# A change to a kernel

A Trainium2 kernel in raw Bass. Each change is traced through the code before it is run; then its result is given, and at the end why.

## The inputs

From the reference program:

~~~python
D_MODEL = 2048
BATCH = 1
SEQ = 256
DEPTH = 1
DEC_BATCH = 8
DEC_SEQ = 8
PAST_LEN = 256
PAGE_SIZE = 128
F32 = jnp.float32
N_META = 16
RMS_EPS = 1e-6
M_H = 4
M_DK = 128
M_DV = 256
M_CHUNK = 64
F_BIAS_INIT = 3.0
A_H = 8
A_DH = 128
IDX_H = 16
IDX_D = 64
TOPK_MAX = 256
Q_BLOCK = 128
REL_BUCKETS = 32
REL_MAX_DIST = 128
PEER_H = 8
PEER_DQ = 256
N_KEYS = 128
N_EXPERTS = N_KEYS * N_KEYS
PEER_TOPK = 16
PEER_BLOCK = 128
IN_SPLITS = (M_H * M_DK, M_H * M_DK, M_H * M_DV, M_H * M_DV, M_H, M_H,
             A_H * A_DH, A_H * A_DH, A_H * A_DH, IDX_H * IDX_D, IDX_D, IDX_H)
P_IN = sum(IN_SPLITS)
MIX = M_H * M_DV + A_H * A_DH
kernel_name = 'mlstm_dsa_peer_hybrid_step'
_drawn_inputs = setup_inputs
def setup_inputs(seed: int = 0) -> dict:
    key = jax.random.key(seed)
    ks = jax.random.split(key, 24)
    n_pages = PAST_LEN // PAGE_SIZE
    n_used = DEC_BATCH * n_pages
    n_pool = n_used + max(1, n_used // 4)
    def nrm(k, shape, s):
        return jax.random.normal(k, shape, F32) * s
    page_table = jax.random.permutation(ks[8], n_pool)[:n_used].reshape(DEC_BATCH, n_pages).astype(jnp.int32)
    return {
        'x_prompt': nrm(ks[0], (BATCH, SEQ, D_MODEL), 1.0),
        'x_sample': nrm(ks[1], (DEC_BATCH, DEC_SEQ, D_MODEL), 1.0),
        'cache_k': nrm(ks[2], (DEPTH, n_pool, PAGE_SIZE, A_H, A_DH), 1.0),
        'cache_v': nrm(ks[3], (DEPTH, n_pool, PAGE_SIZE, A_H, A_DH), 1.0),
        'cache_kidx': nrm(ks[4], (DEPTH, n_pool, PAGE_SIZE, IDX_D), 1.0),
        'state_C': nrm(ks[5], (DEPTH, DEC_BATCH, M_H, M_DK, M_DV), 0.1),
        'state_n': nrm(ks[6], (DEPTH, DEC_BATCH, M_H, M_DK), 0.1),
        'state_m': nrm(ks[7], (DEPTH, DEC_BATCH, M_H), 1.0),
        'page_table': page_table,
        'meta_tokens': nrm(ks[9], (N_META, D_MODEL), 1.0),
        'rel_bias': nrm(ks[10], (REL_BUCKETS, A_H), 0.5),
        'final_norm_g': 1.0 + nrm(ks[11], (D_MODEL,), 0.02),
        'norm1_g': 1.0 + nrm(ks[12], (DEPTH, D_MODEL), 0.02),
        'w_in': nrm(ks[13], (DEPTH, D_MODEL, P_IN), D_MODEL ** -0.5),
        'b_i': nrm(ks[14], (DEPTH, M_H), 0.1),
        'b_f': F_BIAS_INIT + nrm(ks[15], (DEPTH, M_H), 0.1),
        'mh_norm_g': 1.0 + nrm(ks[16], (DEPTH, M_H * M_DV), 0.02),
        'w_out': nrm(ks[17], (DEPTH, MIX, D_MODEL), MIX ** -0.5),
        'norm2_g': 1.0 + nrm(ks[18], (DEPTH, D_MODEL), 0.02),
        'peer_wq': nrm(ks[19], (DEPTH, D_MODEL, PEER_H * PEER_DQ), D_MODEL ** -0.5),
        'peer_k1': nrm(ks[20], (DEPTH, PEER_H, N_KEYS, PEER_DQ // 2), (PEER_DQ // 2) ** -0.5),
        'peer_k2': nrm(ks[21], (DEPTH, PEER_H, N_KEYS, PEER_DQ // 2), (PEER_DQ // 2) ** -0.5),
        'peer_u': nrm(ks[22], (DEPTH, N_EXPERTS, D_MODEL), D_MODEL ** -0.5),
        'peer_v': nrm(ks[23], (DEPTH, N_EXPERTS, D_MODEL), PEER_H ** -0.5),
    }
def setup_inputs(seed=0):
    import zlib
    import numpy as np
    out = dict(_drawn_inputs(seed))
    spreads = {}
    factors = {'final_norm_g': 8.423, 'b_f': 8.0, 'mh_norm_g': 3.107, 'norm2_g': 3.274}
    for name, (base, spread) in spreads.items():
        noise = np.random.default_rng([zlib.crc32(name.encode()), seed]).standard_normal(out[name].shape)
        drawn = base * np.exp(spread * noise) if base else spread * noise
        out[name] = __import__('jax').numpy.asarray(drawn.astype(out[name].dtype))
    for name, factor in factors.items():
        out[name] = (out[name] * factor).astype(out[name].dtype)
    return out
~~~

## The kernel

This version passes the check below. Parts that the changes do not touch are left out, as marked.

~~~python
from contextlib import ExitStack
import numpy as np
import concourse.bass as bass
from concourse import mybir
ALU = mybir.AluOpType
ACT = mybir.ActivationFunctionType
F32 = mybir.dt.float32
I32 = mybir.dt.int32
U32 = mybir.dt.uint32
FR = mybir.dt.float32r
AX_X = mybir.AxisListType.X
P = 128
D = 2048
KC = D // P
META, SEQ, SB, ST = 16, 256, 8, 8
TP = META + SEQ
TS = SB * ST
T = TP + TS
N = SEQ + TS
MH, DK, DV = 4, 128, 256
# ... lines 21 to 30 left out
PH, PK = 8, 16
# ... lines 32 to 53 left out
NG, ND, NW, NF, NH = 4, 4, 6, 7, 4
NQ = 3
HELD = (KC - 2, KC - 1)
RING = KC - len(HELD)
# ... lines 58 to 67 left out
SM = 100
IROWS = MH + IH
def bucket_of(rel):
# ... lines 71 to 73 left out
    scale = np.float32(np.log(128 / half))
    large = half + (np.log(nf / np.float32(half)).astype(np.float32) / scale * np.float32(BUCKETS - half)).astype(np.int32)
# ... lines 76 to 103 left out
    at, packed, col = {}, [], 0
    for name, a in out.items():
        at[name] = (col, a.shape)
# ... lines 107 to 109 left out
def plan_jobs():
# ... lines 111 to 113 left out
    early = [(key, n % 8) for n, key in enumerate(jobs)] + [(("gcols",), 4), (("bias", 0), 5), (("bias", 1), 6)] + [(("bt", h), 4 + h % 4) for h in range(AH)]
# ... lines 115 to 133 left out
    jobs = early + [(key, n % 8) for n, key in enumerate(jobs)]
    lane = 0
    for q in range(SB + 2):
        for key, at_ in (("sL", q), ("sP", q - 1)):
            if 0 <= at_ < SB:
                jobs.append(((key, at_), lane % 6))
# ... lines 140 to 151 left out
    for n, (key, b) in enumerate(jobs):
# ... lines 153 to 155 left out
def build(nc, a, o, consts, const_at):
# ... lines 157 to 159 left out
    def at(name, offset, shape, dt=F32):
        return nc.alloc_sbuf_tensor_at(name, shape, dt, offset=base + offset, align_bytes=4)
    def sem(name):
        return ctx.enter_context(nc.semaphore(name))
    UV_DR = a["peer_uv"]
    ROUNDS = [PH * PK, PH * PK, PH * PK // 2]
    FIRST = [0, PH * PK, 2 * PH * PK]
    TOTAL = sum(ROUNDS)
    COLS = [P, P, TS]
    def tile_of(r):
        t = 0 if r < FIRST[1] else 1 if r < FIRST[2] else 2
        return t, r - FIRST[t]
    APART = tuple(range(3, PH * PK - 4, 4))
    def sums_by(r):
        return r + 1 - sum(1 for n in APART if n <= r)
    def row_used(eng, r):
        if r in APART:
            eng.wait_ge(S["apart_done"], APART.index(r) + 1)
        else:
            eng.wait_ge(S["acc_done"], sums_by(r))
# ... lines 180 to 182 left out
        part, k = n // KC, n % KC
# ... lines 184 to 191 left out
    def tail_sync(sp, out):
        def full_rows(w, part, rows_=range(KC)):
# ... lines 194 to 198 left out
        def weight_rows(w, part):
            for f, k in ((f, k) for f in range(2) for k in range(KC)):
# ... lines 201 to 203 left out
                last = r - NW - 2 * RING
                if r < NW:
                    full_read(sp, 2 * KC - 1)
                elif last < 0:
                    sp.wait_ge(S["wk_used"], 2 * (KC - 1) + r - NW + 1)
                elif last % KC == KC - 1:
                    take(sp, ("wq", 2, 2 * (last // KC) + 1))
                else:
                    sp.wait_ge(S["wk_used"], 2 * (KC - 1) + 2 * RING + last - last // KC + 1)
                sp.dma_start(wk[r % NW][:], w[P * k:P * k + P, HD * f:HD * f + HD]).then_inc(wk_in[r % NW], 16)
        def broadcast(dst, src, done):
            sp.dma_start(dst[:], bass.AP(tensor=src.tensor, offset=src.offset, ap=[[0, P], [1, D]])).then_inc(S[done], 16)
        sp.wait_ge(S["qpad_done"], SB)
        full_rows(a["w_out"][0], 0, range(1))
        sp.wait_ge(S["knew_done"], SB)
        full_rows(a["w_out"][0], 0, range(1, 3))
        take(sp, ("sL", SB - 1))
        full_rows(a["w_out"][0], 0, range(3, 6))
        xp, xs = a["x_prompt"][0], a["x_sample"].rearrange("b t d -> (b t) d")
        yp, ys = o["y_prompt"][0], o["y_sample"].rearrange("b t d -> (b t) d")
        take(sp, ("sP", SB - 1))
        full_rows(a["w_out"][0], 0, range(6, KC // 2))
        evacuated(sp, ("sT2",))
        sp.dma_start(h1[0][:], xp[0:P]).then_inc(S["xr_in"], 16)
        full_rows(a["w_out"][0], 0, range(KC // 2, KC))
        broadcast(g2, a["norm2_g"][0], "g2_in")
        full_rows(a["peer_wq"][0], 1, range(KC // 2))
        sp.dma_start(kT12[:], a["keys"].rearrange("d (n k) -> d n k", n=2 * PH)).then_inc(S["keys_in"], 16)
        full_rows(a["peer_wq"][0], 1, range(KC // 2, KC))
        take(sp, ("wq", 0, 3))
        sp.dma_start(h1[1][:], xp[P:2 * P]).then_inc(S["xr_in"], 16)
        for n in range(2):
            sp.dma_start(h1[2][TS * n:TS * n + TS, :], xs).then_inc(S["xr_in"], 16)
        weight_rows(a["w_out"][0], 2)
        weight_rows(a["peer_wq"][0], 3)
        broadcast(gf, a["final_norm_g"], "gf_in")
# ... lines 240 to 249 stand in the diff
            w = COLS[t]
            if r in APART:
                return
            if j == 0:
                if t == 0:
                    banks_idle(pe, ("pS", 0, 3), range(4, 8))
                elif t == 1:
                    banks_idle(pe, ("pS", 2, 3), range(4))
                elif t == 2:
                    pe.wait_ge(S["y_done"], 1)
            if t and j == 0:
                for d in range(4):
                    pe.matmul(accs[t][d][0:w, :], ident[:, 0:w], h1[t][:, 512 * d:512 * d + 512], start=True, stop=False, skip_group_check=True)
# ... lines 263 to 268 stand in the diff
                    pe.matmul(accs[t][d][0:w, :], ident[:, 0:w], h1[t][:, 512 * d:512 * d + 512], start=False, stop=False, skip_group_check=True)
# ... lines 270 to 276 stand in the diff
            for c in range(AH // 2):
                mm = flip(b[:, c * P:(c + 1) * P], outS[:, c * DH:(c + 1) * DH], P)
            close(mm)
        def query(t, q, what):
            b = open_bank((what, t, q))
            evacuated(pe, (("wq" if what == "qt" else "qt"), t, q))
            for n in range(4):
                part = slice((4 * q + n) * P, (4 * q + n + 1) * P)
                if what == "qt":
                    mm = flip(b[:, n * P:(n + 1) * P], qqn[t][:, part], P)
                else:
                    mm = pe.matmul(b[:, n * P:(n + 1) * P], x2T[t][:, 4 * q + n, :], kT12[:, 4 * q + n, :], start=True, stop=True)
            close(mm)
        def first_query(k):
            if k == KC - 4:
                query(0, 0, "qt")
            elif k == KC - 3:
                pe.wait_ge(S["keys_in"], 16)
                query(0, 0, "pS")
            elif k == KC - 2:
                query(0, 1, "qt")
        def product(part, lhs, beside):
            key = ("wo", "wq")[part % 2]
            if part < 2:
# ... lines 301 to 303 left out
                def cell(k, d):
                    n = KC * part + k
                    pe.wait_ge(S["wk_lo"], n + 1)
                    cols = slice(512 * d, 512 * d + 512)
# ... lines 308 to 352 left out
        def project(g, beside):
# ... lines 354 to 359 left out
            for t in tiles:
                for q in range(4):
                    b = open_bank(("xt", t, q))
                    pe.wait_ge(S["x2n_done"], 4 * t + q + 1)
                    for n in range(4):
                        mm = flip(b[:, n * P:(n + 1) * P], x2n[t][:, (4 * q + n) * P:(4 * q + n + 1) * P], P)
# ... lines 366 to 380 left out
                        beside()
        project(0, lambda: None)
        point, done = [0], [0]
        def beside():
            point[0] += 1
            while done[0] < rounds_by(point[0]) - 1:
                add_rows(done[0])
                done[0] += 1
        project(1, beside)
        while done[0] < TOTAL:
            add_rows(done[0])
            done[0] += 1
    def weight_high(act, n):
        act.wait_ge(wf_in[n % NF], 16 * (n // NF + 1))
        if n >= NH:
            full_read(act, n - NH)
        nc.scalar.copy(wfh[n % NH][:], raw_row(n)[:]).then_inc(S["wk_hi"], 1)
    def weight_low(dve, n):
        dve.wait_ge(S["wk_hi"], n + 1)
        nc.vector.tensor_tensor(wfl[n % NF][:], raw_row(n)[:], wfh[n % NH][:].bitcast(F32), ALU.subtract).then_inc(S["wk_lo"], 1)
    def tail_scalar(act, link):
        def exp_gate(t, h):
            act.wait_ge(S["best_done"], PH * t + h + 1)
# ... lines 404 to 413 stand in the diff
            nc.scalar.activation(ssq[0:w, 0:1], ssq[0:w, 0:1], ACT.Sqrt).then_inc(S["sums_rms"], 1)
        def one_gelu(r):
            t, j = tile_of(r)
            act.wait_ge(S["dot_done"], r + 1)
            dot = dots[t % 2][:, j:j + 1]
            weight = gate[t][:].rearrange("p h k -> p (h k)") if t < 2 else gate2[:]
            nc.scalar.activation(dot, dot, ACT.Gelu).then_inc(S["gelu_done"], 1)
            if t < 2:
                act.wait_ge(S["gate_done"], PH * t + j // PK + 1)
            else:
                act.wait_ge(S["c_rows"], 1)
            act.wait_ge(S["gelu_done"], r + 1)
            nc.scalar.activation(dot, dot, ACT.Copy, scale=weight[:, j:j + 1]).then_inc(S["weight_done"], 1)
            if r not in APART:
                n = sums_by(r) - 1
                if n >= ND:
                    act.wait_ge(S["acc_done"], n - ND + 1)
                act.wait_ge(S["weight_done"], r + 1)
                src = ident if t < 2 else ident2[:]
                nc.scalar.activation(diag[n % ND][:, 0:COLS[t]], src, ACT.Copy, scale=dot).then_inc(S["diag_done"], 1)
            if t and j == 0:
                row_squares(t - 1)
            if t and j == 1:
# ... lines 437 to 440 left out
        def project(g, beside):
            tiles = ((0,), (1, 2))[g]
            def squares_of(t, d):
                evacuated(act, ("wo", t, d))
                part = slice(512 * d, 512 * d + 512)
                return nc.scalar.activation(x2n[t][:, part], h1[t][:, part], ACT.Square, accum_out=nst[t][:, d:d + 1])
# ... lines 447 to 492 left out
            else:
                for f in range(2):
                    for _ in range(KC):
                        beside()
                    if f == 0:
                        act.wait_ge(S["e_done"], PH)
                    for t in tiles:
                        for d in range(2 * f, 2 * f + 2):
                            evacuate(("wq", t, d), qqn[t][:, 512 * d:512 * d + 512])
            beside()
            for t in tiles:
                for q, what in ((0, "qt"), (1, "qt"), (0, "pS"), (2, "qt"), (1, "pS"), (3, "qt"), (2, "pS"), (3, "pS")):
                    evacuate((what, t, q), (x2T if what == "qt" else sc)[t][:, 4 * q:4 * q + 4, :])
                    if what == "pS":
                        beside()
        project(0, lambda: None)
        exp_gate(0, 0)
        point, done = [0], [0]
        gate_at = {HSTEPS * h - 1: (0, h) for h in range(1, PH)}
        for t in (1, 2):
            gate_at.update({POINTS_B + HSTEPS * (PH * (t - 1) + h) + 5: (t, h) for h in range(PH)})
        def beside():
            point[0] += 1
            while done[0] < min(rounds_by(point[0]), TOTAL):
                one_gelu(done[0])
                done[0] += 1
            if point[0] in gate_at:
                exp_gate(*gate_at[point[0]])
        project(1, beside)
        while done[0] < TOTAL:
            beside()
# ... lines 524 to 529 stand in the diff
            if t == 2:
                pool.wait_ge(S["c_rows"], 1)
            ids = expert2 if t == 2 else expert[t]
            for j in range(ROUNDS[t]):
                r = FIRST[t] + j
                if t < 2 and j % PK == 0:
# ... lines 536 to 543 stand in the diff
        def top_pair(tops, places, src):
            link(nc.vector.max(tops[:, 0:8], src))
            link(nc.vector.max_index(places[:, 0:8], tops[:, 0:8], src))
        def next_pair(tops, places, src):
            link(nc.vector.match_replace(src, tops[:, 0:8], src, GONE))
            link(nc.vector.max(tops[:, 8:16], src))
            link(nc.vector.max_index(places[:, 8:16], tops[:, 8:16], src))
        def key_of(n):
            link(nc.vector.tensor_tensor(equal[:], rows3(placef[:, n, :]), cols3(iota[:, 0:PK]), ALU.is_equal))
            link(nc.vector.tensor_tensor(equal[:], equal[:], cols3(bestf[:, n, :]), ALU.mult))
            link(nc.vector.tensor_reduce(slot[:, n, :], equal[:], AX_X, ALU.add))
        def head_step(t, h, u):
            if u < 2:
                if h % 2 == 0 and u == 0:
                    evacuated(dve, ("pS", t, h // 2))
                top_pair(best[:, u, :], besti[:, u, :], sc[t][:, 2 * h + u, :])
                next_pair(best[:, u, :], besti[:, u, :], sc[t][:, 2 * h + u, :])
            elif u == 2:
                link(nc.vector.tensor_tensor(cand[:].rearrange("p (k j) -> p k j", k=PK), rows3(best[:, 0, :]), cols3(best[:, 1, :]), ALU.add))
                link(nc.vector.tensor_copy(bestf[:], besti[:]))
                top_pair(sums, pair, cand[:])
            elif u == 3:
                next_pair(sums, pair, cand[:])
                nc.vector.tensor_tensor(gate[t][:, h, :], sums[:], sums[:, 0:1].to_broadcast([P, PK]), ALU.subtract).then_inc(S["best_done"], 1)
                link(nc.vector.tensor_scalar(place[:, 0, :], pair[:], 4, None, ALU.logical_shift_right))
                link(nc.vector.tensor_scalar(place[:, 1, :], pair[:], 15, None, ALU.bitwise_and))
                link(nc.vector.tensor_copy(placef[:], place[:]))
            elif u == 4:
                key_of(0)
            else:
                key_of(1)
                nc.vector.scalar_tensor_tensor(expert[t][:, PK * h:PK * h + PK], slot[:, 0, :], float(NK), slot[:, 1, :], ALU.mult, ALU.add).then_inc(S["e_done"], 1)
                dve.wait_ge(S["gate_exp"], PH * t + h + 1)
                link(nc.vector.reciprocal(gsum[t][:, h:h + 1], gsum[t][:, h:h + 1]))
                nc.vector.tensor_scalar(gate[t][:, h, :], gate[t][:, h, :], gsum[t][:, h:h + 1], None, ALU.mult).then_inc(S["gate_done"], 1)
        def halves():
            dve.wait_ge(S["e_done"], PH * 3)
            dve.wait_ge(S["gate_done"], PH * 3)
            flat = gate[2][:].rearrange("p h k -> p (h k)")
            for n in range(2):
# ... lines 584 to 593 stand in the diff
            w = COLS[t]
            dve.wait_ge(S["sums_rms"], t + 1)
            link(nc.vector.reciprocal(yst[0:w, 1:2], ssq[0:w, 0:1]))
            dve.wait_ge(S["gf_in"], 16)
# ... lines 598 to 605 stand in the diff
            u = rows_in[r % NG][:, 0:D]
            nc.vector.tensor_tensor_reduce(u, u, x2n[t][:], 1.0, 0.0, ALU.mult, ALU.add, dots[t % 2][:, j:j + 1]).then_inc(S["dot_done"], 1)
        def apart(r):
            n = APART.index(r)
            dve.wait_ge(S["weight_done"], r + 1)
            if n:
                dve.wait_ge(S["apart_done"], n)
            nc.vector.scalar_tensor_tensor(h1[0][:], rows_in[r % NG][:, D:2 * D], dots[0][:, r:r + 1], h1[0][:], ALU.mult, ALU.add).then_inc(S["apart_done"], 1)
        def row_work(r):
            t, j = tile_of(r)
            if t and j == 1:
                row_mean(t - 1)
            if t and j == 2:
                row_out(t - 1)
        def project(g, beside):
            tiles = ((0,), (1, 2))[g]
            def add_input(t, d):
                part = slice(512 * d, 512 * d + 512)
                b = take(dve, ("wo", t, d))
                give(nc.vector.tensor_tensor(h1[t][:, part], h1[t][:, part], b[:], ALU.add), ("wo", t, d))
            if g == 0:
                for n in range(2, KC):
                    weight_low(dve, n)
# ... lines 629 to 646 left out
            for t in tiles:
                link(nc.vector.tensor_reduce(nst[t][:, 5:6], nst[t][:, 0:4], AX_X, ALU.add))
                ins = nc.vector.tensor_scalar(nst[t][:, 4:5], nst[t][:, 5:6], 1.0 / D, EPS, ALU.mult, ALU.add)
# ... lines 650 to 653 left out
            for t in tiles:
                link(nc.vector.reciprocal(nst[t][:, 5:6], nst[t][:, 4:5]))
                for q in range(4):
                    part = slice(512 * q, 512 * q + 512)
                    nc.vector.scalar_tensor_tensor(x2n[t][:, part], h1[t][:, part], nst[t][:, 5:6], g2[:, part], ALU.mult, ALU.mult).then_inc(S["x2n_done"], 1)
# ... lines 659 to 681 left out
        left = [(0, h, u) for h in range(1, PH) for u in range(HSTEPS)]
        def beside():
            point[0] += 1
            last = min(rounds_by(point[0]), TOTAL)
            step = True
            while done[0] < last or step:
                r, done[0] = done[0], min(done[0] + 1, last)
                if r < last:
                    one_dot(r)
                    if r - 1 in APART:
                        apart(r - 1)
                if done[0] == last:
                    if left:
                        head_step(*left.pop(0))
                    step = False
                if r < last:
                    row_work(r)
        project(1, beside)
        for t in (1, 2):
            left += [(t, h, u) for h in range(PH) for u in range(HSTEPS)]
            while left:
                beside()
            if t == 2:
# ... lines 705 to 712 stand in the diff
        ident, ones, iota = c0[:, 0:P], c0[:, P:2 * P], c0[:, 2 * P:3 * P]
        gcol = at("gcol", 1536, [P, 56])
        rms1 = at("rms1", 5888, [P, 6])
        small = 7232
        PR = 29696
        CH = T * 4
        projT = at("projT", PR, [P, NJ, T])
        xnat = at("xnat", PR, [P, 3, D])
        WR = PR + NJ * CH
        wring = [at(f"wring{s}", WR + s * 16384, [P, KC, LD]) for s in range(2)]
        mixA, mixB = [at(f"mix{n}", WR + 33024 + 8192 * n, [P, KC, P]) for n in range(2)]
        mixC = at("mixC", WR + 33024 + 16384, [P, KC, TS])
        mix = (mixA, mixB, mixC)
        NR = WR + 33024 + KC * CH
        av_nat = at("av_nat", NR + 16704, [P, 4, AH * DH])
        g1 = at("g1", 8192, [P, D])
        squares = at("squares", 16384, [P, D])
        grow = at("grow", 6016, [56, P])
        xnh = at("xnh", NR + 512, [P, KC, T], FR)
        xnl = at("xnl", WR + 33024, [P, KC, T], FR)
        wh = [at(f"wh{s}", NR + 22016 + 8192 * s, [P, KC, P], FR) for s in range(2)]
        wl = [at(f"wl{s}", WR + s * 16384, [P, KC, LD], FR) for s in range(2)]
        CS = NR + 41024
# ... lines 736 to 767 left out
        bi = at("bi", small, [MH, 1])
        bf = at("bf", small + 4, [MH, 1])
        m0 = at("m0", small + 8, [MH, SB])
        pages = at("pages", small + 40, [1, SB * 2], I32)
        nrow = at("nrow", small + 104, [SB * MH, P])
        relb = at("relb", small + 616, [BUCKETS, AH])
        npr = at("npr", small + 648, [P, MH])
        nsa = at("nsa", small + 664, [P, SB * MH])
# ... lines 776 to 802 left out
        kT = [at(f"kT{s}", o_, [P, AH, KS]) for s, o_ in enumerate((NR, 113408, PR + 14528))]
        pz = at("pz", 96768, [P, 2, AH, 2 * HS - ST])
        vpage = [at(f"vpage{s}", o_, [P, 2, AH * DH]) for s, o_ in enumerate((PR + 6336, NR + 8448, PR + 22976, PR + 14528))]
# ... lines 806 to 817 left out
        h1 = [at(f"h1_{n}", 8192 + 8192 * n, [P, D]) for n in range(3)]
        rows_in = [at(f"rows_in{n}", 32768 + 16384 * n, [P, 2 * D]) for n in range(NG)]
# ... lines 820 to 822 left out
        wf = [at(f"wf{n}", o_, [P, D]) for n, o_ in enumerate(full_at)]
        wfl = [at(f"wfl{n}", o_, [P, D], FR) for n, o_ in enumerate(full_at)]
        wfh = [at(f"wfh{n}", o_, [P, D], FR) for n, o_ in enumerate((29696, 54272, 46080, 37888))]
        held = [at(f"held{n}", o_, [P, D]) for n, o_ in enumerate((WR + 33024, 162560))]
        lh = at("lh", 16640, [P, KC, P], FR)
        ll = at("ll", 176384, [P, KC, P], FR)
        TK = 124928
        sums = at("sums", TK, [P, PK])
        pair = at("pair", TK + 64, [P, PK], U32)
        best = at("best", TK + 128, [P, 2, PK])
        besti = at("besti", TK + 256, [P, 2, PK], U32)
        bestf = at("bestf", TK + 384, [P, 2, PK])
        place = at("place", TK + 512, [P, 2, PK], U32)
        placef = at("placef", TK + 640, [P, 2, PK])
        slot = at("slot", TK + 768, [P, 2, PK])
        cand = at("cand", TK + 896, [P, PK * PK])
        equal = at("equal", TK + 1920, [P, PK, PK])
        gsum = [at(f"gsum{n}", TK + 2944 + 32 * n, [P, PH]) for n in range(3)]
        ssq = at("ssq", TK + 3040, [P, 4])
        yst = at("yst", TK + 3056, [P, 4])
        nst = [at(f"nst{n}", TK + 3072 + 32 * n, [P, 8]) for n in range(3)]
        ident2 = at("ident2", TK + 3168, [P, TS])
        gf = at("gf", WR + 33024, [P, D])
        mix2 = at("mix2", 128512, [P, KC, P])
        x2n = [at(f"x2n{n}", 154368 + 8192 * n, [P, D]) for n in range(3)]
        x2T = [at(f"x2T{n}", o_, [P, KC, P]) for n, o_ in enumerate((178944, WR + 33024 + 8192, 128512))]
        qqn = [at(f"qqn{n}", o_, [P, D]) for n, o_ in enumerate((187136, 178944, 187136))]
        sc = [at(f"sc{n}", o_, [P, 2 * PH, NK]) for n, o_ in enumerate((187136, 178944, 187136))]
        kT12 = at("kT12", 195328, [P, 2 * PH, NK])
        g2 = at("g2", 203520, [P, D])
        expert = [at(f"expert{n}", 2048 + 512 * n, [P, PH * PK], I32) for n in range(3)]
        gate = [at(f"gate{n}", 3584 + 512 * n, [P, PH, PK]) for n in range(3)]
# ... lines 855 to 860 stand in the diff
        bank_free = [sem(f"bank_free{i}") for i in range(8)]
        mm_ready = sem("mm_ready")
        S = {n: sem(n) for n in (
            "const_in", "ki_sent", "v_sent", "m_sent", "small_in", "x_in0", "x_in1", "x_in2", "g1_in", "mean_done", "rms_done",
            "gate_rows", "bhot_in", "bt_in", "act_step", "vec_step", "square", "square_used",
            "rnorm_sqrt", "rnorm_done", "xn_done", "xnh_done", "xnl_done", "w_hi", "w_lo", "w_in0", "w_in1",
            "proj_mm", "proj_lo", "proj_hi", "gates", "gates_ln", "rows_done", "rows_exp",
            "decay_done", "decay_raw", "exp_step", "den", "var", "mk_copied", "mix_done", "ssq", "rms", "cout_sent", "c_in", "c_sent",
            "head_zero", "kwz_done", "natk_sent0", "natk_sent1", "out_sent", "row_sent", "relu_used", "logit_done",
            "exp_done", "prob_done", "iqz_zero", "iqz_done", "ki_in", "iqz_half", "sO_done", "pz_zero", "knew_done", "wz_done", "keepS_done",
# ... lines 871 to 877 stand in the diff
        wf_in = [sem(f"wf_in{n}") for n in range(NF)]
        def take(eng, key):
            eng.wait_ge(mm_ready, JOB[key] + 1)
            return bank[HOME[key]]
        def give(ins, key):
            return ins.then_inc(bank_free[HOME[key]], 1)
        def evacuated(eng, key):
            eng.wait_ge(bank_free[HOME[key]], TURN[key] + 1)
        def banks_idle(eng, key, which=range(8)):
            for b in which:
                n = sum(1 for k in JOB if HOME[k] == b and JOB[k] <= JOB[key])
                if n > 0:
                    eng.wait_ge(bank_free[b], n)
        def tile_width(n):
            return SM if n == 1 else P
        def tile_tokens(n):
            return META if n >= 2 and SLOTS[n - 2] in NO_META else 0
        def evacuated_by(n):
            return ("proj_lo", 2 * (n // 4) + n % 4) if n % 4 < 2 else ("proj_hi", 2 * (n // 4) + n % 4 - 1)
        scale_k = float(DK) ** -0.5
        scale_a = float(DH) ** -0.5
        scale_i = float(ID) ** -0.5 * float(IH) ** -0.5
        block = ctx.enter_context(nc.Block())
        outs_sent = [0]
        @block.sync
        def _(sp):
            def out(dst, src):
                outs_sent[0] += 1
                sp.dma_start(dst, src).then_inc(S["out_sent"], 16)
# ... lines 907 to 921 left out
            sp.dma_start(g1[:], bass.AP(tensor=g.tensor, offset=g.offset, ap=[[0, P], [1, D]])).then_inc(S["g1_in"], 16)
# ... lines 923 to 946 left out
            src = bass.AP(tensor=rb_dram.tensor, offset=rb_dram.offset, ap=[[1, P], [RW, AH], [1, BTW]])
            sp.dma_start(bt_raw[:], src).then_inc(S["bt_in"], 16)
            for h in range(AH):
                src = bass.AP(tensor=rb_dram.tensor, offset=rb_dram.offset + RW * h + 8, ap=[[1, ST], [1, KS]])
# ... lines 951 to 994 left out
            for i, (_, w_) in enumerate(NAT):
                sp.dma_start(rows_out("kidx", i), nki[0:w_, i, :]).then_inc(S["ki_sent"], 16)
            for i, (_, w_) in enumerate(NAT):
# ... lines 998 to 1035 left out
        def _(pe):
# ... lines 1037 to 1065 left out
            def head_rows(h):
# ... lines 1067 to 1078 left out
                for f in range(2):
                    b = open_bank(("nV", h, f))
                    for j, (c, w) in enumerate(NAT):
                        mm = flip(b[0:w, j * P:(j + 1) * P], projT[:, J_MV + 2 * h + f, c:c + w], P)
                    close(mm)
            def head_sums(h):
                b = open_bank(("nK", h))
                for j, (c, w) in enumerate(NAT):
# ... lines 1087 to 1100 left out
                halves_ = [b[TS // 2 * n:TS // 2 * n + TS // 2, 0:DV + 1] for n in range(2)]
                wide = qz[:].rearrange("p b x -> p (b x)")
                for q in range(SB // 2):
                    for n in range(2):
                        at_ = n * SB // 2 * (TS // 2 + ST) + q * TS // 2
                        pe.matmul(halves_[n], wide[:, at_:at_ + TS // 2], C0[:, n * SB // 2 + q, :], start=(q == 0), stop=False, skip_group_check=True)
                for n in range(2):
                    mm = pe.matmul(halves_[n], gatedS[:, TS // 2 * n:TS // 2 * n + TS // 2], mv_nat[0:TS, 3, :], start=False, stop=True, skip_group_check=True)
                close(mm)
            def head_states(h):
                pe.wait_ge(S["kwz_done"], h + 1)
                for n, q in enumerate(SAMPLE_ORDER):
                    g = SAMPLE_BANK[q]
                    rows_ = slice(TS // 2 * (q // 4), TS // 2 * (q // 4) + TS // 2)
# ... lines 1115 to 1138 left out
            for i, (_, w) in enumerate(XTILES):
# ... lines 1140 to 1148 left out
            for n in range(1, TILES):
# ... lines 1150 to 1153 left out
                if n == HEAD_FIRST - 2:
# ... lines 1155 to 1157 left out
                    for j, (c, w) in enumerate(NAT):
                        mm = flip(b[0:w, MH * j:MH * j + MH], crow[:, c:c + w], MH)
                    for j, (c, w) in enumerate(NTILES):
# ... lines 1161 to 1187 left out
            for i, (c, w) in enumerate(NAT):
                mm = flip(b[0:w, ID * i:ID * i + ID], ikT[0:ID, c:c + w], ID)
            close(mm)
            for i, (c, w) in enumerate(NAT):
# ... lines 1192 to 1299 left out
        def _(act):
            steps = [0]
            def link(ins):
                steps[0] += 1
                ins.then_inc(S["act_step"], 1)
                act.wait_ge(S["act_step"], steps[0])
# ... lines 1306 to 1354 left out
            def head_squares(h):
                b = take(act, ("nK", h))
                nc.scalar.mul(mk_nat[:], b[0:TS, 3 * P:4 * P], scale_k).then_inc(S["mk_copied"], 1)
                for i in range(2):
                    b = take(act, ("mN", h, i))
                    nc.scalar.activation(hst[:, i:i + 1], b[:, DV:DV + 1], ACT.Abs).then_inc(S["den"], 1)
                    nc.scalar.activation(hnorm[i][:], b[:, 0:DV], ACT.Square, accum_out=hst[:, 3 + i:4 + i]).then_inc(S["ssq"], 1)
                b = take(act, ("sN", h))
                nc.scalar.activation(hst[0:TS, 2:3], b[0:TS, DV:DV + 1], ACT.Abs).then_inc(S["den"], 1)
                nc.scalar.activation(hnormS[:], b[0:TS, 0:DV], ACT.Square, accum_out=hst[0:TS, 5:6]).then_inc(S["ssq"], 1)
                b = bank[HOME["nK", h]]
                act.wait_ge(S["decay_done"], 2 * h + 2)
                for j in range(3):
                    w = NAT[j][1]
                    ins = nc.scalar.activation(kw[0:w, j, :], b[0:w, j * P:(j + 1) * P], ACT.Copy, scale=dlast[0:w, j:j + 1])
# ... lines 1370 to 1380 left out
            for n in range(1, TILES + 2):
# ... lines 1382 to 1388 left out
                if n == 4:
                    act.wait_ge(S["gates"], 1)
                    link(nc.scalar.activation(tmp[:], tmp[:], ACT.Exp, scale=-1.0))
                    nc.scalar.activation(tmp[:], tmp[:], ACT.Ln, bias=1.0).then_inc(S["gates_ln"], 1)
                elif n == 9:
                    act.wait_ge(S["rows_done"], 1)
                    nc.scalar.activation(erow[:], mrow[:], ACT.Exp, scale=-1.0)
# ... lines 1396 to 1407 left out
            for i, (_, w) in enumerate(NAT):
                ins = nc.scalar.copy(nki[0:w, i, :], b[0:w, ID * i:ID * i + ID])
            give(ins, ("natki",))
            for i, (_, w) in enumerate(NAT):
# ... lines 1412 to 1414 left out
            for i in range(2):
                for h in range(AH + 3):
                    if h < AH:
                        k = i * AH + h
                        act.wait_ge(S["logit_done"], k + 1)
                        nc.scalar.activation(logit[k % 3][:, 0:SEEN[i]], logit[k % 3][:, 0:SEEN[i]], ACT.Exp, bias=st[:, k % 2:k % 2 + 1], scale=-1.0,
# ... lines 1421 to 1460 left out
        def _(pool):
# ... lines 1462 to 1470 left out
            for h in range(MH):
# ... lines 1472 to 1475 left out
                nc.gpsimd.tensor_tensor(kwz[:], keys_, ends, ALU.mult).then_inc(S["kwz_done"], 1)
# ... lines 1477 to 1480 left out
            for n in range(2):
                rows_ = slice(ID * n, ID * n + ID)
# ... lines 1483 to 1506 left out
        def _(dve):
            steps = [0]
            def link(ins):
                steps[0] += 1
                ins.then_inc(S["vec_step"], 1)
                dve.wait_ge(S["vec_step"], steps[0])
            def row_scale(i):
# ... lines 1514 to 1516 left out
                nc.vector.tensor_scalar(r, r, 1.0 / D, EPS, ALU.mult, ALU.add).then_inc(S["mean_done"], 1)
                dve.wait_ge(S["rms_done"], i + 1)
                link(nc.vector.reciprocal(s, r))
                dve.wait_ge(S["g1_in"], 16)
                nc.vector.scalar_tensor_tensor(xnat[0:w, i, :], xnat[0:w, i, :], s, g1[0:w, :], ALU.mult, ALU.mult).then_inc(S["xn_done"], 1)
# ... lines 1522 to 1528 left out
            def low(n):
                w = tile_width(n)
                dve.wait_ge(S["w_hi"], n)
                part = slice(P * (n % 2), P * (n % 2) + w)
# ... lines 1533 to 1538 left out
            def gate_inputs():
# ... lines 1540 to 1544 left out
                link(nc.vector.tensor_scalar(tmp[:], mrow[:], -1.0, None, ALU.mult))
# ... lines 1546 to 1556 left out
            def index_sum(i, h):
# ... lines 1558 to 1560 left out
                if h == 0:
                    ins = nc.vector.tensor_scalar(keep[i][:, 0:w], relu[k % 3][:, 0:w], wcol[:, i, 0:1], None, ALU.mult)
                else:
                    ins = nc.vector.scalar_tensor_tensor(keep[i][:, 0:w], relu[k % 3][:, 0:w], wcol[:, i, h:h + 1], keep[i][:, 0:w], ALU.mult, ALU.add)
                ins.then_inc(S["relu_used"], 1)
                dve.wait_ge(S["relu_used"], k + 1)
            def best_eight(i, n):
# ... lines 1568 to 1573 left out
                if n == TOPK_P // 8 - 1:
                    link(nc.vector.tensor_scalar(scores, scores, -2.0e38, NEG, ALU.is_gt, ALU.mult))
                    link(nc.vector.tensor_tensor(scores, scores, causal, ALU.add))
            mask = const("decay_p")
            def head_decay(h):
# ... lines 1579 to 1587 left out
                give(nc.vector.tensor_tensor(qz[:, :, 0:ST], projT[:, J_MQ + h, TP:T].rearrange("p (b t) -> p b t", t=ST),
                                             b[:, N:N + TS].rearrange("p (b t) -> p b t", t=ST), ALU.mult), ("mR", h))
# ... lines 1590 to 1592 left out
                for j in range(3):
                    w = NAT[j][1]
                    part = gated[0:w, j, SINCE[j]:SEQ]
                    nc.vector.scalar_tensor_tensor(part, b[0:w, SCORE_AT[j]:SCORE_AT[j] + SEQ - SINCE[j]], scale_k, part, ALU.mult, ALU.mult)
                dve.wait_ge(S["decay_done"], 2 * h + 2)
                give(nc.vector.scalar_tensor_tensor(gatedS[:], b[0:TS, SCORE_AT[3]:SCORE_AT[3] + TS], scale_k, decayS[:], ALU.mult, ALU.mult), ("mS", h))
            def head_norm(h):
# ... lines 1600 to 1602 left out
                link(nc.vector.scalar_tensor_tensor(hst[:, 6:9], hst[:, 0:3], EPS, hst[:, 0:3], ALU.mult, ALU.mult))
                dve.wait_ge(S["ssq"], 3 * (h + 1))
                nc.vector.scalar_tensor_tensor(hst[:, 3:6], hst[:, 3:6], 1.0 / DV, hst[:, 6:9], ALU.mult, ALU.add).then_inc(S["var"], 1)
                dve.wait_ge(S["rms"], h + 1)
                link(nc.vector.reciprocal(hst[:, 9:12], hst[:, 3:6]))
                for i in range(2):
                    give(nc.vector.tensor_scalar(hnorm[i][:], b[i][:, 0:DV], hst[:, 9 + i:10 + i], None, ALU.mult), ("mN", h, i))
                give(nc.vector.tensor_scalar(hnormS[:], b[2][0:TS, 0:DV], hst[0:TS, 11:12], None, ALU.mult), ("sN", h))
            def head_states(h):
                for g, pair in enumerate(((0, 1), (4, 5), (2, 3), (6, 7))):
                    b = take(dve, ("sC", h, g))
                    for q in pair:
                        ins = nc.vector.scalar_tensor_tensor(C0[:, q, 0:DV], C0[:, q, 0:DV], abc[:, q:q + 1], b[:, DV * (q % 2):DV * (q % 2) + DV], ALU.mult, ALU.add)
                    give(ins, ("sC", h, g))
            def head_turns(h):
# ... lines 1618 to 1627 left out
                link(nc.vector.tensor_tensor(state_n, n0[:, :, h], abc[:], ALU.mult))
# ... lines 1629 to 1635 left out
            for n in range(1, TILES + 2):
# ... lines 1637 to 1661 left out
                elif 48 <= n < 56:
# ... lines 1663 to 1665 left out
                    link(nc.vector.tensor_scalar(slot_, slot_, gcol[:, n:n + 1], None, ALU.mult))
                elif n == HEAD_FIRST - 1:
# ... lines 1668 to 1670 left out
                    for j, (_, w) in enumerate(NAT):
                        nc.vector.tensor_copy(ccol[0:w, j, :], b[0:w, MH * j:MH * j + MH])
                    for j, (_, w) in enumerate(NTILES):
# ... lines 1674 to 1693 left out
            for c, w in NTILES:
                nc.vector.tensor_tensor(mix[c // P][:, 0:AH, :], projT[:, J_MV:J_MV + AH, META + c:META + c + w],
                                        projT[:, J_MO:J_MO + AH, META + c:META + c + w], ALU.mult).then_inc(S["mix_done"], 1)
            for i, (_, w) in enumerate(NAT):
# ... lines 1698 to 1708 left out
            for i in range(2):
                if i:
                    dve.wait_ge(S["iqz_zero"], 1)
                    b = take(dve, ("wrep",))
                    give(nc.vector.tensor_tensor(n_block(wz), b[:, 0:TS].rearrange("p (b t) -> p b t", t=ST),
                                                 const("same_t").rearrange("p (b t) -> p b t", t=ST), ALU.mult), ("wrep",))
                    evacuated(dve, ("wrep",))
                    dve.sem_inc(S["wz_done"], 1)
                for h in range(AH + 1):
                    if h < AH:
# ... lines 1719 to 1723 left out
                        give(nc.vector.scalar_tensor_tensor(logit[k % 3][:, 0:w], b[:, 0:w], scale_a, bt[:, h, P - P * i:P - P * i + w], ALU.mult, ALU.add), ("aL", i, h))
# ... lines 1725 to 1727 left out
                    if h:
                        k = i * AH + h - 1
                        dve.wait_ge(S["exp_done"], k + 1)
                        link(nc.vector.reciprocal(st[:, 4 + k % 2:5 + k % 2], st[:, 2 + k % 2:3 + k % 2]))
                        nc.vector.tensor_scalar(logit[k % 3][:, 0:SEEN[i]], logit[k % 3][:, 0:SEEN[i]], st[:, 4 + k % 2:5 + k % 2], None, ALU.mult).then_inc(S["prob_done"], 1)
# ... lines 1733 to 1742 left out
            link(nc.vector.tensor_scalar(keepS[:], scoreS[:], -2.0e38, NEG, ALU.is_gt, ALU.mult))
# ... lines 1744 to 1746 left out
            for q in range(SB + 1):
# ... lines 1748 to 1750 left out
                if q < SB:
# ... lines 1752 to 1754 left out
                    give(nc.vector.scalar_tensor_tensor(logitS[q % 2][:], b[:, 0:KS], scale_a, biasS[:], ALU.mult, ALU.add), ("sL", q))
                    evacuated(dve, ("sL", q))
                    nc.vector.tensor_reduce(stS[:, q % 2:q % 2 + 1], logitS[q % 2][:], AX_X, ALU.max, negate=True).then_inc(S["logitS_done"], 1)
                if q:
                    n = q - 1
                    dve.wait_ge(S["expS_done"], q)
                    link(nc.vector.reciprocal(top8S[:, n % 2:n % 2 + 1], stS[:, 2 + n % 2:3 + n % 2]))
                    nc.vector.tensor_scalar(newS[:, ST * n:ST * n + ST], logitS[n % 2][:, PAST:KS], top8S[:, n % 2:n % 2 + 1], None, ALU.mult)
                    nc.vector.tensor_scalar(logitS[n % 2][:, 0:PAST], logitS[n % 2][:, 0:PAST], top8S[:, n % 2:n % 2 + 1], None, ALU.mult).then_inc(S["probS_done"], 1)
            b = take(dve, ("sQ",))
            for h in range(AH):
                ins = nc.vector.tensor_tensor(pzn[:, h, :].rearrange("p (n t) -> p n t", t=ST),
                                              b[0:TS, head_row_at(h):head_row_at(h) + ST].rearrange("p (a t) -> p a t", a=1).to_broadcast([TS, SB, ST]),
                                              same8[:].rearrange("p (n a) -> p n a", a=1).to_broadcast([TS, SB, ST]), ALU.mult)
# ... lines 1769 to 1775 left out
OUTS = [("y_prompt", (1, SEQ, D)), ("y_sample", (SB, ST, D)),
# ... lines 1777 to 1780 left out
def kernel(**inputs):
# ... lines 1782 to 1794 left out
    small = np.zeros((D, SM), w.dtype)
    small[:, 0:ID] = w[:, C_IK:C_IK + ID]
    small[:, ID:ID + MH] = w[:, C_IG:C_IG + MH]
    small[:, ID + MH:ID + MH + IH] = w[:, C_IW:C_IW + IH]
    small[:, 96:96 + MH] = w[:, C_FG:C_FG + MH]
    arrays["in_w_small"] = small
    a["w_small"] = nc.dram_tensor("in_w_small", small.shape, F32, kind="ExternalInput").ap()
    arrays["in_peer_uv"] = np.concatenate([arrays.pop("in_peer_u")[0], arrays.pop("in_peer_v")[0]], 1)
    a["peer_uv"] = nc.dram_tensor("in_peer_uv", arrays["in_peer_uv"].shape, F32, kind="ExternalInput").ap()
# ... lines 1804 to 1809 left out
    arrays["in_keys"] = np.ascontiguousarray(keys.transpose(3, 0, 1, 2).reshape(P, 2 * PH * NK))
# ... lines 1811 to 1817 left out
~~~

## The check

Each version is built for the chip and then run in the instruction-level simulator with its race detector on. The run must end, and the outputs must be finite and agree with the reference within bounds. A version can fail by a data race, a semaphore race, a deadlock, NaN or inf, wrong values, a read of memory that it has not written, or a refusal by the build. The simulator fills memory that was never written with NaN and refuses most reads of bytes that still belong to an earlier tile. The race detector takes semaphore waits and drains, with what follows from them, as order. Queue order serves between TensorE's matmuls and transposes, except in the row-tile case below; on another engine it does not order a compute instruction's write after an earlier compute instruction's read, whatever the distance. It also counts as data races, when nothing orders them, two engines on one PSUM bank and 32-partition quadrant, reads included; two matmuls from different row tiles of one tiling mode into one bank and quadrant; and two Pool instructions in which different Q7 cores both read or both write the same 16 partitions, the cores being counted from each operand's start partition. A wait on an engine's compute instruction covers its earlier compute instructions. Most reads of SBUF or PSUM bytes last written under another tensor's name are refused, padding included.

## Change 1, to the kernel above

~~~diff
--- before.py
+++ after.py
@@ -240,10 +240,14 @@
         for t in range(2):
             sp.wait_ge(S["y_done"], t + 1)
             out(yp[P * t:P * t + P], h1[t][:])
-        for d in range(4):
-            part = slice(512 * d, 512 * d + 512)
-            sp.wait_ge(S["y_done"], 3 + d)
-            out(ys[:, part], h1[2][0:TS, part])
+        for n in range(2):
+            for d in (n, 2 + n):
+                part = slice(512 * d, 512 * d + 512)
+                if d < 2:
+                    sp.wait_ge(S["y_done"], 3 + n)
+                else:
+                    sp.wait_ge(S["y_high"], 1 + n)
+                out(ys[:, part], x2n[2][0:TS, part])
     def tail_tensor(pe, open_bank, close, flip):
         def add_rows(r):
             t, j = tile_of(r)
@@ -263,6 +267,8 @@
             pe.wait_ge(S["diag_done"], sums_by(r))
             pe.wait_ge(row_in[r % NG], 16 * (r // NG + 1))
             last = j == ROUNDS[t] - 1
+            if r == TOTAL - 1:
+                pe.wait_ge(S["last_v"], 16)
             if t == 0 and last:
                 pe.wait_ge(S["apart_done"], len(APART))
                 for d in range(4):
@@ -270,7 +276,10 @@
             for d in range(4):
                 mm = pe.matmul(accs[t][d][0:w, :], diag[(sums_by(r) - 1) % ND][:, 0:w], rows_in[r % NG][:, D + 512 * d:D + 512 * d + 512],
                                start=(r == 0), stop=last, skip_group_check=True)
-            mm.then_inc(S["acc_done"], 1)
+                if r == TOTAL - 1:
+                    mm.then_inc(S["last_sums"], 1)
+            if r < TOTAL - 1:
+                mm.then_inc(S["acc_done"], 1)
         def sample_turn():
             b = open_bank(("sT2",))
             evacuated(pe, ("sO",))
@@ -404,10 +413,16 @@
             nc.scalar.activation(gate[t][:, h, :], gate[t][:, h, :], ACT.Exp, accum_out=gsum[t][:, h:h + 1]).then_inc(S["gate_exp"], 1)
         def row_squares(t):
             w = COLS[t]
-            row_used(act, FIRST[t] + ROUNDS[t] - 1)
+            if t < 2:
+                row_used(act, FIRST[t] + ROUNDS[t] - 1)
             for d in range(4):
+                if t == 2:
+                    act.wait_ge(S["last_sums"], d + 1)
                 ins = nc.scalar.activation(h1[t][0:w, 512 * d:512 * d + 512], accs[t][d][0:w, :], ACT.Square, accum_out=ssq[0:w, d:d + 1])
-            ins.then_inc(S["sums_sq"], 1)
+                if t == 2:
+                    ins.then_inc(S["last_sq"], 1)
+            if t < 2:
+                ins.then_inc(S["sums_sq"], 1)
         def row_root(t):
             w = COLS[t]
             act.wait_ge(S["sums_ms"], t + 1)
@@ -524,6 +539,11 @@
         nc.scalar.activation(nst[0][:, 6:7], ident[:, 0:1], ACT.Sqrt)
         row_squares(2)
         row_root(2)
+        act.wait_ge(S["z_done"], 4)
+        act.wait_ge(S["y_scale"], 1)
+        for d in (2, 3):
+            part = x2n[2][0:TS, 512 * d:512 * d + 512]
+            nc.scalar.activation(part, part, ACT.Copy, scale=yst[0:TS, 1:2]).then_inc(S["y_high"], 1)
     def tail_pool(pool):
         take(pool, ("wq", 0, 3))
         for t in range(3):
@@ -536,8 +556,14 @@
                     pool.wait_ge(S["e_done"], PH * t + j // PK + 1)
                 if r >= NG:
                     row_used(pool, r - NG)
-                nc.gpsimd.indirect_dma_start(out=rows_in[r % NG][:], out_offset=None, in_=UV_DR,
-                                             in_offset=bass.IndirectOffsetOnAxis(ap=ids[:, j:j + 1], axis=0)).then_inc(row_in[r % NG], 16)
+                at_ = bass.IndirectOffsetOnAxis(ap=ids[:, j:j + 1], axis=0)
+                if r < TOTAL - 1:
+                    nc.gpsimd.indirect_dma_start(out=rows_in[r % NG][:], out_offset=None, in_=UV_DR, in_offset=at_).then_inc(row_in[r % NG], 16)
+                else:
+                    halves_ = UV_DR.rearrange("e (s d) -> (e s) d", s=2)
+                    for n, landed in enumerate((row_in[r % NG], S["last_v"])):
+                        nc.gpsimd.indirect_dma_start(out=rows_in[r % NG][:, D * n:D * n + D], out_offset=None, in_=halves_,
+                                                     in_offset=bass.IndirectOffsetOnAxis(ap=last_ids[:, n:n + 1], axis=0)).then_inc(landed, 16)
     def tail_vector(dve, link):
         rows3 = lambda v: v.rearrange("p (k a) -> p k a", a=1).to_broadcast([P, PK, PK])
         cols3 = lambda v: v.rearrange("p (a k) -> p a k", a=1).to_broadcast([P, PK, PK])
@@ -584,10 +610,16 @@
                 half = slice(TS * n, TS * n + TS)
                 link(nc.vector.tensor_copy(gate2[half, :], flat[half, half]))
                 ins = nc.vector.tensor_copy(expert2[half, :], expert[2][half, half])
-            ins.then_inc(S["c_rows"], 1)
+            link(ins)
+            last = expert2[:, PH * PK // 2 - 1:PH * PK // 2]
+            nc.vector.tensor_scalar(last_ids[:, 0:1], last, 1, None, ALU.logical_shift_left)
+            nc.vector.tensor_scalar(last_ids[:, 1:2], last, 1, 1, ALU.logical_shift_left, ALU.bitwise_or).then_inc(S["c_rows"], 1)
         def row_mean(t):
             w = COLS[t]
-            dve.wait_ge(S["sums_sq"], t + 1)
+            if t < 2:
+                dve.wait_ge(S["sums_sq"], t + 1)
+            else:
+                dve.wait_ge(S["last_sq"], 4)
             link(nc.vector.tensor_reduce(yst[0:w, 0:1], ssq[0:w, 0:4], AX_X, ALU.add))
             nc.vector.tensor_scalar(ssq[0:w, 0:1], yst[0:w, 0:1], 1.0 / D, EPS, ALU.mult, ALU.add).then_inc(S["sums_ms"], 1)
         def row_out(t):
@@ -598,8 +630,23 @@
             for d in range(4):
                 part = slice(512 * d, 512 * d + 512)
                 ins = nc.vector.scalar_tensor_tensor(h1[t][0:w, part], accs[t][d][0:w, :], yst[0:w, 1:2], gf[0:w, part], ALU.mult, ALU.mult)
-                if t == 2 or d == 3:
+                if d == 3:
                     ins.then_inc(S["y_done"], 1)
+        def last_out():
+            dve.wait_ge(S["gf_in"], 16)
+            for d in range(4):
+                part = slice(512 * d, 512 * d + 512)
+                if d == 3:
+                    row_mean(2)
+                dve.wait_ge(S["last_sq"], d + 1)
+                nc.vector.tensor_tensor(x2n[2][0:TS, part], accs[2][d][0:TS, :], gf[0:TS, part], ALU.mult).then_inc(S["z_done"], 1)
+            dve.wait_ge(S["sums_rms"], 3)
+            nc.vector.reciprocal(yst[0:TS, 1:2], ssq[0:TS, 0:1]).then_inc(S["y_scale"], 1)
+            dve.wait_ge(S["z_done"], 4)
+            dve.wait_ge(S["y_scale"], 1)
+            for d in range(2):
+                part = x2n[2][0:TS, 512 * d:512 * d + 512]
+                nc.vector.tensor_scalar(part, part, yst[0:TS, 1:2], None, ALU.mult).then_inc(S["y_done"], 1)
         def one_dot(r):
             t, j = tile_of(r)
             dve.wait_ge(row_in[r % NG], 16 * (r // NG + 1))
@@ -705,8 +752,7 @@
                 halves()
         while done[0] < TOTAL:
             beside()
-        row_mean(2)
-        row_out(2)
+        last_out()
     with ctx:
         NC0 = 3 * P
         c0 = at("c0", 0, [P, NC0])
@@ -855,6 +901,7 @@
         dots = [at(f"dots{n}", 5120 + 512 * n, [P, PH * PK]) for n in range(2)]
         expert2 = at("expert2", small, [P, PH * PK // 2], I32)
         gate2 = at("gate2", small + 256, [P, PH * PK // 2])
+        last_ids = at("last_ids", small + 512, [P, 2], I32)
         bank = [ctx.enter_context(nc.psum_tensor(f"bank{i}", [P, 512], F32)) for i in range(8)]
         accs = [bank[4:8], bank[0:4], bank[4:8]]
         rb_dram = nc.dram_tensor("rb_dram", (AH, RW), F32).ap()
@@ -871,7 +918,7 @@
             "qpad_zero", "qpad_done", "k_in0", "k_in1", "k_in2", "v_in0", "v_in1", "v_in2", "v_in_last", "logitS_done", "expS_done", "probS_done",
             "best_done", "gate_exp", "e_done", "wk_used", "wk_hi", "wk_lo", "lhs_hi", "lhs_lo", "xr_in", "g2_in", "keys_in", "norm_sq", "norm_ms", "norm_rms",
             "x2n_done", "mix_dup", "c_rows",
-            "dot_done", "gelu_done", "gate_done", "weight_done", "diag_done", "acc_done", "apart_done", "sums_sq", "sums_ms", "sums_rms", "y_done", "gf_in",
+            "dot_done", "gelu_done", "gate_done", "weight_done", "diag_done", "acc_done", "apart_done", "sums_sq", "sums_ms", "sums_rms", "y_done", "gf_in", "last_v", "last_sums", "last_sq", "z_done", "y_scale", "y_high",
         )}
         row_in = [sem(f"row_in{n}") for n in range(NG)]
         wk_in = [sem(f"wk_in{n}") for n in range(NW)]
~~~

### Trace

1. Hunks in order.
 - SP output: `ys` now reads `x2n[2]` instead of `h1[2]`, waiting on `y_done` 3, 4 and `y_high` 1, 2.
 - PE `add_rows`: the last round waits `last_v`; its four matmuls increment `last_sums`, not `acc_done`.
 - ACT `row_squares(2)`: a wait per bank on `last_sums`, an increment per bank of `last_sq`.
 - ACT end: two scaled copies in place on `x2n[2]`, columns 1024 to 2047, incrementing `y_high`.
 - Pool: the last gather is split into two, through `last_ids`, on `row_in` and `last_v`.
 - DVE `halves`: computes `last_ids`, moves the `c_rows` increment.
 - DVE `row_mean`, `row_out`, new `last_out`; the final calls replaced.
 - A new tensor `last_ids` and six semaphores.

2. Round numbers. `ROUNDS` is 128, 128, 64, so TOTAL = 320 and the last r is 319, with t = 2, j = 63, slot 319 % 4 = 3. `APART` lies within 3 to 123, so r = 319 is never apart.

3. Is `last_ids` clear of its neighbours? `small` = 7232; `gate2` is 64 fp32 at 7488, ending at 7744. `last_ids` is 8 bytes at 7744 to 7752, and `h1[0]` starts at 8192. `nrow` covered 7336 to 7848 in the early phase, the same region that `expert2` and `gate2` reuse. Tensors in the left-out allocation lines cannot be checked. Both columns are written under the name `last_ids` on all 128 partitions before any read, so no unwritten byte is met.

4. Are the index values right? `last` is column 63 of `expert2`. `link(ins)` waits for the second `expert2` copy, and that wait covers the first half's copy. Column 0 is `last << 1` = 2e, and column 1 is `(last << 1) | 1` = 2e + 1. Both ops of the second instruction are bit-vector ops, which the Trainium skill's page "DVE: scalar operands, raw-bit mode, write accounting and state across instructions" gives as exact on the 32-bit lane. The rearrange `"e (s d) -> (e s) d"` makes row 2e the u half and row 2e + 1 the v half of a 4096-wide row, since `in_peer_uv` concatenates u and v along axis 1. The largest index is 2·16383 + 1 = 32767, inside the 32768 rows. Strides 4096 and 2048 merge exactly, so the view is a plain contiguous one.

5. Does Pool read `last_ids` in time? `pool.wait_ge(S["c_rows"], 1)` at t == 2 stands before the loop. The increment sits on the second shift, and a wait on an engine's compute instruction covers its earlier compute instructions, so the column 0 write and the gathers' `expert2` reads are covered. ACT's `c_rows` wait for `gate2` is met by the same later increment.

6. Can the two last DMAs overwrite a row in use? `row_used(pool, 315)` waits `acc_done >= sums_by(315)`. That matmul follows `diag_done`, `weight_done`, `gelu_done`, `dot_done` for 315, so the DVE in-place product on the u half is also finished. Both halves of slot 3 are free.

7. Landing counts. `row_in[3]` receives 16 from the u gather, so its total remains 16·80 = 1280, which is what `one_dot(319)` and PE wait for. `one_dot` touches only `[:, 0:D]`; the v gather writes `[:, D:2*D]`, disjoint bytes. PE reads the v half after `pe.wait_ge(S["last_v"], 16)`, a semaphore with one DMA on it. An intermediate count cannot pass that wait; the page "DMA: Bandwidth & Descriptors" says only the full 16 means all data landed.

8. Who waited for the last `acc_done`? It now ends at sums_by(318). Pool waits at most to sums_by(315). ACT's diag reuse waits `n - ND + 1` with n = sums_by(319) - 1, three below the new maximum. `row_squares(2)` no longer calls `row_used`. No printed wait reaches the removed value. Likewise `sums_sq` stops at 2, and `row_mean(2)` waits `last_sq` 4 instead.

9. PSUM banks at the end. accs[2] is banks 4 to 7. PE's matmul d increments `last_sums`; ACT reads bank 4 + d after d + 1, while PE may be writing bank 5 + d. These are different banks. The DVE product on bank 4 + d waits `last_sq >= d + 1`, so ACT has left that bank and is at most on a later one. For d = 3 the wait is 4. No two engines meet on one bank. PE matmuls complete in program order, so count d + 1 names bank d.

10. ACT's writes in `row_squares(2)`. `h1[2]` was read by PE at j == 0 of t = 2; `last_sums` is a later PE instruction, so the read is covered. `ssq` was last read by the DVE reciprocal of `row_out(1)`, run after r = 258. `last_sums` follows `dot_done` 320, a later DVE instruction, so that read is covered as well.

11. Does the DVE write to `x2n[2]` race with the reads of `one_dot`? Queue order on DVE would not serve for a write after a read. The chain is `one_dot(319)` → `dot_done` 320 → gelu, weight, diag → PE → `last_sums` → `last_sq` 1, and `dve.wait_ge(S["last_sq"], d + 1)` precedes the first write. PE's `x2T` flips of `x2n[2]` came before PE's final matmuls, so they are behind the same wait. This access closes by that one line.

12. Statistics. `row_mean(2)` reduces four `ssq` columns after `last_sq` 4, linked, and then overwrites `ssq[:, 0:1]`, giving `sums_ms` = 3. ACT's `row_root(2)` waits 3 and gives `sums_rms` = 3. DVE waits 3, then writes `yst[:, 1:2]`; its earlier readers, in `row_out(1)`, lie before `dot_done` 320. The reciprocal's column is separate from `yst[:, 0:1]`.

13. Deadlock? DVE's `row_mean(2)` needs only `last_sq`, which ACT raises before `row_root(2)` waits. ACT then waits `z_done` 4 and `y_scale` 1, both produced by DVE without any further ACT step except `sums_rms`, already issued. No cycle.

14. Final scaling. DVE waits both `z_done` 4 and `y_scale` 1 before scaling d = 0, 1; ACT waits the same before d = 2, 3. Column ranges 0 to 1023 and 1024 to 2047 are disjoint. `scale=yst[0:TS, 1:2]` is a per-partition pointer, legal for ACTIVATE by the page "ScalarE: Activation LUTs". One PSUM input and one SBUF input in the DVE product is legal. The value is acc·gf·(1/rms), the former product in another order.

15. Output counts. `y_done` is 1 and 2 after t = 0, 1 (`if d == 3`), then 3 and 4 from d = 0, 1. SP takes d = 0 at 3, d = 2 at `y_high` 1, d = 1 at 4, d = 3 at `y_high` 2. Four stores remain, so `outs_sent` is unchanged. All 2048 columns are stored. PE's `y_done` 1 at t == 2 is unaffected.

16. Semaphore total: six more. The sum is not formed here; printed names suggest room.

17. Weighing: no fault is found in printed lines. The riskiest new access is the DVE write into `x2n[2]` after `one_dot` read it, closed by `dve.wait_ge(S["last_sq"], d + 1)`; second is the split gather, closed by `pe.wait_ge(S["last_v"], 16)`. What remains open is the builder's view of the rearranged gather source and the unseen allocations. The forecast is a pass.

Verdict before the run: it passes the check (chance of passing: 88 in 100).

### Result

The version passed the check. It also gave the right result on a Trainium2 chip.

## Why change 1 passed

A near version failed with a data race:

~~~text
PsumBankConflict: PSUM bank conflict (core 0): Activation READ(bank4) and the earlier DVE READ(bank4) both use PSUM bank 4, partitions 0-31, and nothing orders them: the earlier instruction is DVE instruction #2012 and engine Activation is only synchronized with DVE instructions through #2011.
Prior Instruction I-15921 : DVE TensorTensor wait:S[last_sums]>=1 out=[dt.float32@x2n2_222_set:[[2048, 64], [1, 512]]] in=[dt.float32@bank4_set:[[512, 64], [1, 512]], dt.float32@gf_218_set:[[2048, 64], [1, 512]]] op=AluOpType.mult  update:S[z_done]++1
[cut]
~~~

From that version to this one:

~~~diff
--- before.py
+++ after.py
@@ -420,5 +420,8 @@
                     act.wait_ge(S["last_sums"], d + 1)
                 ins = nc.scalar.activation(h1[t][0:w, 512 * d:512 * d + 512], accs[t][d][0:w, :], ACT.Square, accum_out=ssq[0:w, d:d + 1])
-            ins.then_inc(S["sums_sq"], 1)
+                if t == 2:
+                    ins.then_inc(S["last_sq"], 1)
+            if t < 2:
+                ins.then_inc(S["sums_sq"], 1)
         def row_root(t):
             w = COLS[t]
@@ -614,5 +617,8 @@
         def row_mean(t):
             w = COLS[t]
-            dve.wait_ge(S["sums_sq"], t + 1)
+            if t < 2:
+                dve.wait_ge(S["sums_sq"], t + 1)
+            else:
+                dve.wait_ge(S["last_sq"], 4)
             link(nc.vector.tensor_reduce(yst[0:w, 0:1], ssq[0:w, 0:4], AX_X, ALU.add))
             nc.vector.tensor_scalar(ssq[0:w, 0:1], yst[0:w, 0:1], 1.0 / D, EPS, ALU.mult, ALU.add).then_inc(S["sums_ms"], 1)
@@ -631,7 +637,8 @@
             for d in range(4):
                 part = slice(512 * d, 512 * d + 512)
-                dve.wait_ge(S["last_sums"], d + 1)
+                if d == 3:
+                    row_mean(2)
+                dve.wait_ge(S["last_sq"], d + 1)
                 nc.vector.tensor_tensor(x2n[2][0:TS, part], accs[2][d][0:TS, :], gf[0:TS, part], ALU.mult).then_inc(S["z_done"], 1)
-            row_mean(2)
             dve.wait_ge(S["sums_rms"], 3)
             nc.vector.reciprocal(yst[0:TS, 1:2], ssq[0:TS, 0:1]).then_inc(S["y_scale"], 1)
@@ -912,5 +919,5 @@
             "best_done", "gate_exp", "e_done", "wk_used", "wk_hi", "wk_lo", "lhs_hi", "lhs_lo", "xr_in", "g2_in", "keys_in", "norm_sq", "norm_ms", "norm_rms",
             "x2n_done", "mix_dup", "c_rows",
-            "dot_done", "gelu_done", "gate_done", "weight_done", "diag_done", "acc_done", "apart_done", "sums_sq", "sums_ms", "sums_rms", "y_done", "gf_in", "last_v", "last_sums", "z_done", "y_scale", "y_high",
+            "dot_done", "gelu_done", "gate_done", "weight_done", "diag_done", "acc_done", "apart_done", "sums_sq", "sums_ms", "sums_rms", "y_done", "gf_in", "last_v", "last_sums", "last_sq", "z_done", "y_scale", "y_high",
         )}
         row_in = [sem(f"row_in{n}") for n in range(NG)]
~~~

The easiest place to break was the end, where ACT and DVE both read the accumulators of `accs[2] = bank[4:8]`. ACT squares bank d once `last_sums` reaches d + 1, and DVE multiplies the same bank by `gf`. Both read, but the check counts two engines on one bank and 32-partition quadrant as a race, reads included. The Trainium skill's PSUM page says the hardware reports such reads as `PSUM_COLLISION` too.

The line that keeps it right is `dve.wait_ge(S["last_sq"], d + 1)`, paired with `ins.then_inc(S["last_sq"], 1)` on each ACT square. DVE enters a bank only after ACT has left it, and ACT never returns to it.

In the near version DVE waited on `last_sums` instead. PE's one increment then released ACT and DVE on the same bank together. The message names that pair on bank4: an Activation READ, and DVE TensorTensor `I-15921` with `wait:S[last_sums]>=1`, writing `x2n2`, with nothing ordering them.

For the fourth bank, `row_mean(2)` now precedes the product and waits for `last_sq` 4, which also covers the `ssq` columns.

The trace in hindsight. The forecast was right. Step 9 decided it: it asked whether ACT and DVE could share a bank and closed that with the `last_sq` wait, exactly what the near version lacks. Recounting holds: `APART` has 31 rounds, so `acc_done` now ends at 288, and the highest diag wait is 285; `row_in[3]` ends at 1280; `last_ids` spans bytes 7744 to 7752.

Step 17 ranked the `x2n[2]` write as riskiest; the near run shows the bank order of step 9 was the tighter place. Step 16's "printed names suggest room" was a guess, and step 3 left unseen allocations open. The passing build and run settle those, the builder's view of the split gather, and its index values.

To carry over. When a second engine is made to consume PSUM banks bank by bank beside a first reader, check that its per-bank wait covers the first reader's read, as a wait on the first reader's increment does, and not only the matmul, because reads by two engines on one bank and quadrant conflict when nothing orders them.
